# Two transformer layers with windowed attention, gated linear recurrence and feed-forward network

A Trainium2 kernel in raw Bass, and a series of changes to it. Each change is traced through the code, then its result is given.

The kernel holds activations in SBUF at fixed offsets and runs `DEPTH` layers, each engine with its own program and its own `Fori` loops, ordered only by counting semaphores. The pool engine splits each weight tile into `WH` and `WL`, and PE forms each projection in three passes. In `head_round`, sixteen steps interleave a head's projection quarters, eight attention blocks of the pair with the same number and the recurrence of the head before it. ACT copies each query block into `QB`, evacuates projections and applies the exponentials, while DVE does the softmax statistics, the recurrence factors and the norms. Several buffers share bytes on purpose: `GH` lies over `OF`, `GL` over `GATE`, and `AH` over `QF`.

## The inputs

The reference program's inputs, by name, type and shape:

~~~text
x: float32 [1, 1024, 1024]
positions: int32 [1, 1024]
norm1_g: float32 [2, 1024]
w_in: float32 [2, 1024, 4864]
q_norm_g: float32 [2, 64]
k_norm_g: float32 [2, 64]
sinks: float32 [2, 8]
lb_logits: float32 [2, 512]
hg_norm_g: float32 [2, 128]
w_branch_a: float32 [2, 512, 1024]
w_branch_b: float32 [2, 512, 1024]
w_out: float32 [2, 1024, 1024]
norm2_g: float32 [2, 1024]
w_up: float32 [2, 1024, 5632]
conv_w: float32 [2, 3, 2816]
conv_b: float32 [2, 2816]
w_down: float32 [2, 2816, 1024]
~~~

## The kernel

This version passes the check below. Parts that the changes do not touch are left out, as marked.

~~~python
import concourse.bass as bass
import concourse.mybir as mybir
import numpy as np
F32 = mybir.dt.float32
F32R = mybir.dt.float32r
I32 = mybir.dt.int32
U8 = mybir.dt.uint8
ALU = mybir.AluOpType
ACT = mybir.ActivationFunctionType
AX = mybir.AxisListType
ds = bass.ds
P = 128
SEQ, D, DEPTH = 1024, 1024, 2
CHUNK, HD, NQ, NKV = 64, 64, 8, 2
ROT = HD // 4
NH = 4
DFF = 2816
EPS = 1e-6
THETA = 500000.0
NEG = -1e30
HALF = SEQ // 2
NB = SEQ // P
KT = D // P
FT = DFF // P
PAIRS = NQ // 2
COL_K, COL_V = 512, 640
COL_HQ, COL_HF, COL_HI, COL_HG, COL_GA, COL_GB = 768, 1280, 1792, 2304, 2816, 3840
PG1, PG2, PHG, PLB, PQG, PKG, PCW, PCB = 0, 8, 16, 17, 21, 22, 23, 89
NROW = 111
POML, PSINK, NPAR = 111, 115, 123
C_ID, C_ONES, C_BLK, C_ROT, C_MASK, C_FREQ, C_LEV = 0, 128, 256, 384, 512, 896, 897
NCONST = C_LEV + 7 * P
LEVELS = (0, 32, 16, 8, 4, 2, 1)
W_QK, W_HEAD, W_MERGE, W_OUT, W_FFN, W_LAYER = 0, 6, 22, 46, 54, 120
O_HEAD, O_MERGE, O_OUT, O_FFN, O_LAYER = 6, 22, 54, 62, 194
B_PRO, B_NORM1, B_QK, B_HEAD, B_NORM2, B_LAYER = 18, 0, 2, 24, 128, 130
HG_USES = 12
HEAD_USES = 2 * HG_USES + 2
CONST_LOADS, PARAM_LOADS = 16 * 3, 16 * 11 * DEPTH
HIDDEN_GROUPS = FT // 2
MERGED = [(j, half) for half in range(2) for j in range(KT - 1)] + [(KT - 1, half) for half in range(2)]
TINY = 2.0 ** -63
# ... lines 43 to 71 left out
    def __init__(self, eng, sem, rnd, size):
        self.eng, self.sem, self.base, self.size, self.n = eng, sem, rnd * size, size, 0
    def __call__(self, ins):
        self.n += 1
        ins.then_inc(self.sem, 1)
        self.eng.wait_ge(self.sem, self.base + self.n)
    def end(self):
        assert self.n == self.size, (self.sem, self.n, self.size)
def apart(eng, sem):
    eng.wait_ge(sem, 1)
def taken_before(l, o, par):
    return 1 + l * O_LAYER + o - par
def taken(l, o, par, half):
    return taken_before(l, o, par) + half + 1
def used(l, w, n):
    return 8 * (l * W_LAYER + w) + n
def use(l, b):
    return B_PRO + l * B_LAYER + b
def qk_sum_use(i):
    return B_QK + 2 + 2 * max(2 * i - 1, 0)
def qk_rotate_use(i):
    return B_QK + 2 + 2 * min(2 * i + 2, 9)
def head_use(t):
    return B_HEAD + 2 + HEAD_USES * t
def token_major_use(t):
    return B_HEAD + HEAD_USES * t
def halves(t, c):
    return t.rearrange("p (b two c) -> p b two c", two=2, c=c)
def build(nc, A, out):
# ... lines 101 to 104 left out
    def at(name, off, shape, dt=F32):
        return nc.alloc_sbuf_tensor_at(name, [P] + list(shape), dt, offset=off)
    XT = at("x_t", R1, [KT, SEQ])
    MG = at("merged", R1, [KT, SEQ])
    KF = at("k_feat", R1, [P + SEQ])
    VT = at("v_tok", R1 + 4608, [NB + 1, P])
    CUM = at("cum", R1 + 9216, [SEQ])
    QS = at("hg_q", R1 + 13312, [SEQ])
    KK = at("hg_k", R1 + 17408, [SEQ])
    IT = at("hg_i_tok", R1 + 21504, [NB, P])
    TMP = at("evac", R1 + 25600, [SEQ])
    STATE = at("state", R1 + 29696, [5, P])
    EL = at("exp_last", R1 + 32256, [SEQ // CHUNK])
    HH = at("h_hi", R2, [KT, SEQ], F32R)
    HL = at("h_lo", R2 + 32768, [KT, SEQ], F32R)
    XIN = at("x_in", R2, [NB, D])
    AH = at("a_hi", R3, [4, SEQ], F32R)
    AL = at("a_lo", R3 + 16384, [4, SEQ], F32R)
    GH = at("g_hi", R3 + 32768, [4, SEQ], F32R)
    GL = at("g_lo", R3 + 49152, [4, SEQ], F32R)
    QF = at("q_feat", R3, [4, SEQ])
    OF = at("o_feat", R3 + 32768, [4, SEQ])
    GATE = at("gate", R3 + 49152, [4, SEQ])
    QR = [at(f"qk_raw{i}", R3 + x, [SEQ]) for i, x in enumerate((32768, 45056))]
    SQ = [at(f"qk_sq{i}", R3 + x, [SEQ]) for i, x in enumerate((36864, 61440))]
    T2 = at("qk_rotated", R3 + 40960, [SEQ])
    QKR = at("qk_rs", R3 + 28672, [SEQ])
    ROPE = at("rope", R3 + 53248, [2, SEQ])
    NSQ = at("norm_sq", R3 + 32768, [4, HALF])
    NACC = at("norm_sum", R3 + 40960, [SEQ])
    NRS = at("norm_rs", R3 + 45056, [SEQ])
    NHF = at("norm_h", R3 + 49152, [2, HALF])
    ANG = [at(f"ang{i}", R3 + 4096 * i, [SEQ]) for i in range(5)]
    POSI = at("pos_i", R3 + 20480, [SEQ], I32)
    PROW = at("par_rows", R3 + 24576, [2, P])
    LEVF = at("level_f", R3 + 28672, [896])
    OUTB = at("out_rows", R3, [2, D])
    UH = at("u_hi", R3, [2, 2, SEQ], F32R)
    UL = at("u_lo", R3 + 16384, [2, 2, SEQ], F32R)
    CB = at("conv_in", R3 + 32768, [2, SEQ + 2])
    CO = at("conv_out", R3 + 41088, [2, SEQ])
    UF = at("u_f", R3 + 49280, [2, SEQ])
    r = R4
    def more(name, shape, size, dt=F32):
        nonlocal r
        r += size
        return at(name, r - size, shape, dt)
    RAW = more("w_raw", [2, SEQ], 8192)
    WH = more("w_hi", [2, SEQ], 8192, F32R)
    WL = more("w_lo", [2, SEQ], 8192, F32R)
    CONST = more("consts", [C_LEV], 3616)
    LEVM = more("level_masks", [7, P], 896, U8)
    PARA = more("par_all", [DEPTH, NPAR], 992)
    PAR = more("par", [NPAR], 512)
    SA = at("sig", r, [2, SEQ])
    E = more("decay", [3, HALF], 6144)
    ST = more("s_t", [4, P], 2048)
    QE = more("q_decayed", [HALF], 2048)
    KE = more("k_decayed", [HALF], 2048)
    QB = more("q_block", [P], 512)
    PR = more("probs", [2, 2 * P], 2048)
    PT = more("probs_t", [4, P], 2048)
    GA = [at(f"gates_{i}", x, [1, SEQ]) for i, x in enumerate((R1, R1 + 4096, R1 + 25600, r - 4096))]
    STAT = more("stats", [16], 64)
    SMALL = more("small", [32], 128)
    assert r <= 229344, r
    IDENT, ONES = CONST[:, C_ID:C_ID + P], CONST[:, C_ONES:C_ONES + P]
    FREQ = CONST[:, C_FREQ:C_FREQ + 1]
    BLK, ROTM = CONST[:, C_BLK:C_BLK + P], CONST[:, C_ROT:C_ROT + P]
    G = [nc.alloc_psum_tensor(f"gemm{i}", [P, 512], F32) for i in range(4)]
    SC = nc.alloc_psum_tensor("scores", [P, 512], F32)
    PX = nc.alloc_psum_tensor("probs_x", [P, 512], F32)
    SM = [nc.alloc_psum_tensor(f"small_ps{i}", [P, 512], F32) for i in range(2)]
    XS = nc.dram_tensor("x_spill", [P, KT, SEQ], F32, kind="Internal")
    RS = nc.dram_tensor("rope_spill", [P, 2, SEQ], F32, kind="Internal")
# ... lines 180 to 249 left out
    def _(sp):
# ... lines 251 to 267 left out
        for b in range(2):
            sp.dma_start(XIN[:, 4 * b:4 * b + 4, :], x_rows[:, 4 * b:4 * b + 4, :]).then_inc(s_xin[b], 16)
        def load(l, w, slot, parts, waited=False):
            assert len(parts) == 3
            if not waited:
                apart(sp, s_mg)
                sp.wait_ge(s_rawfree, l * W_LAYER + w + 1)
            for dst, src in parts:
                sp.dma_start(dst, src).then_inc(s_raw[slot], 16)
        def columns(l, w, slot, name, col):
            dst = RAW[:, slot, :].rearrange("p (k c) -> p k c", k=KT)
            src = A[name][l].rearrange("(k p) n -> p k n", p=P)
            load(l, w, slot, [(dst[:, a:b, :], src[:, a:b, ds(col, P)]) for a, b in ((0, 3), (3, 6), (6, 8))])
# ... lines 281 to 300 left out
            def branches(w, slot, j):
                dst = RAW[:, slot, :].rearrange("p (k c) -> p k c", k=KT)
                wa = A["w_branch_a"][l].rearrange("(g t p) n -> g p t n", g=2, t=PAIRS)
                wb = A["w_branch_b"][l].rearrange("(k p) n -> p k n", p=P)
                load(l, w, slot, [(dst[0:HD, 0:4, :], wa[0][:, :, ds(j * P, P)]),
                                  (dst[HD:P, 0:4, :], wa[1][:, :, ds(j * P, P)]),
                                  (dst[:, 4:8, :], wb[:, :, ds(j * P, P)])])
# ... lines 308 to 327 left out
            def up(g, w):
                for i in range(2):
                    columns(l, w + 2 * i, 0, "w_up", (2 * g + i) * P)
                    columns(l, w + 2 * i + 1, 1, "w_up", (2 * g + i) * P + DFF)
            def down(g, w):
                for h in range(2):
                    dst = RAW[:, h, :].rearrange("p (k n) -> p k n", k=2)
                    src = A["w_down"][l].rearrange("(k p) n -> p k n", p=P)
                    c = h * HALF
                    load(l, w + h, h, [(dst[:, 0:1, :], src[:, ds(2 * g, 1), c:c + HALF]),
                                    (dst[:, 1:2, 0:256], src[:, ds(2 * g + 1, 1), c:c + 256]),
                                    (dst[:, 1:2, 256:HALF], src[:, ds(2 * g + 1, 1), c + 256:c + HALF])])
# ... lines 340 to 348 left out
        for b in range(NB):
            sp.wait_ge(s_sr, use(DEPTH, 2 * b + 1) + 1)
            sp.dma_start(out_rows[b], OUTB[:, b % 2, :]).then_inc(s_out[b % 2], 16)
        for i in range(2):
# ... lines 353 to 358 left out
        def split(w, slot):
            pool.wait_ge(s_raw[slot], 24 * (w - slot) + 48)
            pool.tensor_tensor(WH[:, slot, :], RAW[:, slot, :], ONES[:, 0:1].to_broadcast([P, SEQ]),
                               ALU.mult).then_inc(s_whi, 1)
            pool.wait_ge(s_whi, w + 1)
            pool.tensor_tensor(WL[:, slot, :], RAW[:, slot, :], WH[:, slot, :].bitcast(F32),
                               ALU.subtract).then_inc(s_split, 1)
            pool.wait_ge(s_split, w + 1)
            pool.tensor_tensor(SMALL[:, 2:3], SMALL[:, 0:1], SMALL[:, 1:2], ALU.add).then_inc(s_rawfree, 1)
# ... lines 368 to 375 left out
    def _(pe):
        pe.wait_ge(s_const, CONST_LOADS)
        pe.wait_ge(s_params, PARAM_LOADS)
        for b in range(B_PRO):
            if b >= 2:
                pe.wait_ge(s_sr, b - 1)
            bank = SM[b % 2]
            if b < 2:
# ... lines 384 to 392 left out
        def small(l, b, par):
            pe.wait_ge(s_sr, use(l, b) - 1)
            return SM[par]
        def passes(slot, xh, xl, half, weights, dst, marks, part=None):
            steps = [(a, x, k) for k in range(len(weights))
                     for a, x in ((WH, xh), (WH, xl), (WL, xh))]
            total = len(steps)
            lo, hi = (0, total) if part is None else (part * total // 2, (part + 1) * total // 2)
            for n in range(lo, hi):
                a, x, k = steps[n]
                mm = pe.matmul(dst, a[:, slot, weights[k]], x(k, half), start=(n == 0),
                               stop=(n == total - 1))
                if (n + 1) * marks % total == 0:
                    mm.then_inc(s_gemm, 1)
        def moving(t):
            return lambda k, half: t[:, k, half * HALF:(half + 1) * HALF]
        whole = [slice(k * P, (k + 1) * P) for k in range(KT)]
        def tile(l, w, slot, o, par, half, part=None):
            if part in (None, 0) and half == 0:
                pe.wait_ge(s_split, l * W_LAYER + w + 1)
                pe.wait_ge(s_taken[par], taken_before(l, o, par))
            passes(slot, moving(HH), moving(HL), half, whole, G[2 * par + half][:, :], 4, part)
        def norm_sum(l, n, b):
            for half in range(2):
                pe.wait_ge(s_acc, (2 * l + n) * 14 + 7 * (half + 1))
                bank = small(l, b + half, half)
                pe.matmul(bank[:, :], ONES, NACC[:, half * HALF:(half + 1) * HALF],
                          start=True, stop=True).then_inc(s_sw, 1)
        def qk_sum(l, i):
            for half in range(2):
                bank = small(l, qk_sum_use(i) + half, half)
                pe.wait_ge(s_qkq, l * 10 + 2 * i + half + 1)
                pe.matmul(bank[:, :], BLK, SQ[i % 2][:, half * HALF:(half + 1) * HALF],
                          start=True, stop=True).then_inc(s_sw, 1)
        def qk_rotate(l, i):
            pe.wait_ge(s_qkn, l * 5 + i + 1)
            for half in range(2):
                bank = small(l, qk_rotate_use(i) + half, half)
                pe.matmul(bank[:, :], ROTM, QR[i % 2][:, half * HALF:(half + 1) * HALF],
                          start=True, stop=True).then_inc(s_sw, 1)
        def to_token_major(l, b, src):
            for half in range(2):
                bank = small(l, b + half, half)
                for i in range(4):
                    c = (4 * half + i) * P
                    mm = pe.transpose(bank[:, i * P:(i + 1) * P], src[:, c:c + P], IDENT)
                mm.then_inc(s_sw, 1)
        def att_scores(l, t, m):
            pe.wait_ge(s_qb, (4 * l + t) * 8 + m + 1)
            for h in range(2):
                rows = slice(h * HD, (h + 1) * HD)
                if h == 1:
                    pe.wait_ge(s_as, 2 * ((4 * l + t) * 8 + m) + 1)
                pe.matmul(SC[:, h * 192:(h + 1) * 192], QB[rows, :],
                          KF[rows, m * P + CHUNK:(m + 2) * P], start=True, stop=True).then_inc(s_as, 1)
        def att_transpose(l, t, m):
            pe.wait_ge(s_ap, (4 * l + t) * 8 + m + 1)
            for n in range(4):
                mm = pe.transpose(PX[:, n * P:(n + 1) * P], PR[:, n // 2, (n % 2) * P:(n % 2 + 1) * P],
                                  IDENT)
            mm.then_inc(s_at, 1)
        def att_values(l, t, m):
            pe.wait_ge(s_ac, (4 * l + t) * 8 + m + 1)
            for h in range(2):
                rows = slice(h * HD, (h + 1) * HD)
                for kb in range(2):
                    mm = pe.matmul(PX[rows, 0:P], VT[:, m + kb, rows], PT[:, 2 * h + kb, :],
                                   start=(kb == 0), stop=(kb == 1))
            mm.then_inc(s_ao, 1)
        def hg_step(l, t, step):
# ... lines 463 to 466 left out
            def product(n, lhs, rhs):
                bank = small(l, b + n, n % 2)
                for i in range(4):
                    c = slice(i * P, (i + 1) * P)
                    mm = pe.matmul(bank[:, c], lhs[:, c], rhs[:, c], start=True, stop=True)
                mm.then_inc(s_sw, 1)
# ... lines 473 to 484 left out
            if s == 6:
                pe.wait_ge(s_sr, use(l, token_major_use(t) + 1) + 1)
                pe.wait_ge(s_sr, use(l, b + 7) + 1)
                for q in range(2):
                    bank = small(l, b + 8 + q, q)
# ... lines 490 to 499 left out
            if s == 7:
                pe.wait_ge(s_sr, use(l, b + 6) + 1)
                pe.wait_ge(s_qe, rnd * 2 + half + 1)
                bank = small(l, b + 10, 0)
                for c in range(8):
                    cols = slice(c * CHUNK, (c + 1) * CHUNK)
                    pe.matmul(bank[:, cols], IT[:, 4 * half + c // 2, :],
                              ST[:, c // 2, (c % 2) * CHUNK:(c % 2 + 1) * CHUNK], start=True, stop=False)
                    n = 8 * half + c
                    pe.wait_ge(s_state, rnd * 16 + n + 1)
                    mm = pe.matmul(bank[:, cols], STATE[:, n % 5, :], QE[:, cols], start=False, stop=True)
                    if c < 7:
                        mm.then_inc(s_stu, 1)
                mm.then_inc(s_sw, 1)
        def hg_norm_sum(l, t, half):
            pe.wait_ge(s_osq, (4 * l + t) * 2 + half + 1)
            bank = small(l, head_use(t) + HG_USES * half + 11, 1)
            pe.matmul(bank[:, :], ONES, QE[:, :], start=True, stop=True).then_inc(s_sw, 1)
        def head_round(l, t, fresh, behind):
            for u in range(16):
                i, half, part = u // 4, u // 2 % 2, u % 2
                tile(l, 4 * t + (W_HEAD + i), i % 2, 4 * t + (O_HEAD + i), i % 2, half, part)
                if fresh:
                    if not behind and u == 1:
                        qk_sum(l, 4)
                        qk_rotate(l, 3)
                    if not behind and u == 5:
                        qk_rotate(l, 4)
                    if u % 2 == 0:
                        att_scores(l, t, u // 2)
                    else:
                        att_transpose(l, t, u // 2)
                if behind:
                    if u == 8:
                        hg_norm_sum(l, t - 1, 0)
                    hg_step(l, t - 1, u)
                if fresh and u % 2 == 1:
                    att_values(l, t, u // 2)
            if behind:
                hg_norm_sum(l, t - 1, 1)
            if fresh:
                o = 4 * t + (O_HEAD + 1)
                pe.wait_ge(s_taken[1], taken(l, o, 1, 1))
                to_token_major(l, token_major_use(t), TMP)
        with pe.Fori(0, DEPTH) as l:
            norm_sum(l, 0, B_NORM1)
            for w in range(6):
                for half in range(2):
                    if w == 0:
                        pe.wait_ge(s_hlo, (2 * l) * 16 + 8 * (half + 1))
                    tile(l, w, w % 2, w, w % 2, half)
                    if w == 1 and half == 0:
                        pe.wait_ge(s_taken[0], taken(l, 0, 0, 1))
# ... lines 553 to 561 left out
            def branches(w, slot, o):
                pe.wait_ge(s_split, l * W_LAYER + w + 1)
                for i, (xh, xl) in enumerate(((AH, AL), (GH, GL))):
                    pe.wait_ge(s_taken[i], taken_before(l, o + i, i))
                    for half in range(2):
                        passes(slot, moving(xh), moving(xl), half, whole[4 * i:4 * i + 4],
                               G[2 * i + half][:, :], 2)
# ... lines 569 to 587 left out
            norm_sum(l, 1, B_NORM2)
            def up(w, o, wait_h=False):
                for i in range(4):
                    for half in range(2):
                        if wait_h and i == 0:
                            pe.wait_ge(s_hlo, (2 * l + 1) * 16 + 8 * (half + 1))
                        tile(l, w + i, i % 2, o + i, i % 2, half)
# ... lines 595 to 622 left out
    def _(act):
# ... lines 624 to 629 left out
        act.wait_ge(s_lbx, 1)
        f(SMALL[:, 8:16], SMALL[:, 8:16], ACT.Exp).then_inc(s_lbx, 1)
        def cols(half):
            return slice(half * HALF, (half + 1) * HALF)
        def evac(l, w, o, par, half, dst, func=ACT.Copy, n=None, **kw):
            act.wait_ge(s_gemm, used(l, w, 4 * (half + 1) if n is None else n))
            f(dst, G[2 * par + half][:, :], func, **kw).then_inc(s_taken[par], 1)
        def rsqrt(x, done, n, dst=None):
            dst = x if dst is None else dst
            f(dst, x, ACT.Ln).then_inc(done, 1)
            act.wait_ge(done, 2 * n + 1)
            f(dst, dst, ACT.Exp, scale=-0.5).then_inc(done, 1)
        def norm(l, n):
            r0 = 2 * l + n
            for half in range(2):
                for j in range(KT):
                    i = half * KT + j
                    if half == 0:
                        if n == 0:
                            act.wait_ge(s_x, l * KT + j + 1)
                        else:
                            act.wait_ge(s_taken[j % 2], taken(l, O_OUT + j, j % 2, 1))
                    if j >= 4 or half == 1:
                        k = i - 4
                        act.wait_ge(s_acc, r0 * 14 + 7 * (k // KT) + max(k % KT, 1))
                    f(NSQ[:, i % 4, :], XT[:, j, cols(half)], ACT.Square).then_inc(s_sq, 1)
            for half in range(2):
                act.wait_ge(s_sr, use(l, (B_NORM1, B_NORM2)[n] + half) + 1)
                rsqrt(NRS[:, cols(half)], s_sd, r0 * 2 + half)
            for i in range(2 * KT):
                act.wait_ge(s_h, r0 * 16 + i + 1)
                f(HH[:, i % KT, cols(i // KT)], NHF[:, i % 2, :], ACT.Copy).then_inc(s_hhi, 1)
        def qk_rsqrt(l, i):
            for half in range(2):
                act.wait_ge(s_sr, use(l, qk_sum_use(i) + half) + 1)
                rsqrt(SQ[i % 2][:, cols(half)], s_qks, l * 10 + 2 * i + half, QKR[:, cols(half)])
        def q_block(l, t, m):
            f(QB[:, :], QF[:, ds(t * 1, 1), m * P:(m + 1) * P] if not isinstance(t, int)
              else QF[:, t:t + 1, m * P:(m + 1) * P], ACT.Copy).then_inc(s_qb, 1)
        def att_exp(l, t, m):
            act.wait_ge(s_am, (4 * l + t) * 8 + m + 1)
            for h in range(2):
                f(PR[:, h, CHUNK:], PR[:, h, CHUNK:], ACT.Exp, bias=STAT[:, 4 + h:5 + h],
                  scale=HD ** -0.5, accum_out=STAT[:, 8 + h:9 + h])
            f(STAT[:, 10:12], STAT[:, 6:8], ACT.Exp).then_inc(s_ae, 1)
        def hg_exp(l, t, half, n):
            rnd = (4 * l + t) * 2 + half
            sub = (0, 1, 2, 3, 4, 5, 5, 6)[n]
            act.wait_ge(s_sub, rnd * 7 + sub + 1)
            if n == 6:
                f(QE[:, :], CUM[:, cols(half)], ACT.Exp).then_inc(s_exp, 1)
            else:
                x = KE[:, :] if n == 5 else E[:, (n if n < 5 else 5) % 3, :]
                f(x, x, ACT.Exp).then_inc(s_exp, 1)
        def hg_step(l, t, step):
            half, s = step // 8, step % 8
            for n in {0: (2,), 1: (3,), 2: (4, 5, 6), 3: (7,)}.get(s, ()):
                hg_exp(l, t, half, n)
            if half == 0 and s in (6, 7):
                hg_exp(l, t, 1, s - 6)
            if s == 7:
                act.wait_ge(s_sr, use(l, head_use(t) + HG_USES * half + 10) + 1)
                f(QE[:, :], (OF[:, ds(t, 1), cols(half)]), ACT.Square).then_inc(s_osq, 1)
        def hg_norm(l, t, half):
            act.wait_ge(s_sr, use(l, head_use(t) + HG_USES * half + 11) + 1)
            rsqrt(KE[:, :], s_osd, (4 * l + t) * 2 + half)
        def head_round(l, t, fresh, behind):
            if fresh:
                q_block(l, t, 0)
            for u in range(16):
                if not fresh and u in (5, 9, 13):
                    i = u // 4 - 1
                    for half in range(2):
                        evac(l, W_MERGE + i, O_MERGE + i, i % 2, half, GA[i][:, 0, cols(half)], ACT.Sigmoid)
                if fresh and u in (5, 9):
                    i = u // 4 - 1
                    w, o = 4 * t + (W_HEAD + i), 4 * t + (O_HEAD + i)
                    for half in range(2):
                        if i == 0:
                            evac(l, w, o, 0, half, GATE[:, ds(t, 1), cols(half)], ACT.Silu)
                        else:
                            evac(l, w, o, 1, half, TMP[:, cols(half)])
                if fresh and u % 2 == 0:
                    att_exp(l, t, u // 2)
                    if u < 14:
                        q_block(l, t, u // 2 + 1)
                    if not behind and u == 2:
                        qk_rsqrt(l, 4)
                if behind:
                    if u == 8:
                        hg_norm(l, t - 1, 0)
                    hg_step(l, t - 1, u)
            if behind and not fresh:
                for half in range(2):
                    evac(l, W_MERGE + 3, O_MERGE + 3, 1, half, GA[3][:, 0, cols(half)], ACT.Sigmoid)
                hg_norm(l, t - 1, 1)
            if fresh:
                w, o = 4 * t + (W_HEAD + 2), 4 * t + (O_HEAD + 2)
                for half in range(2):
                    evac(l, w, o, 0, half, QS[:, cols(half)], ACT.Silu)
                for half in range(2):
                    act.wait_ge(s_gemm, used(l, w + 1, 4 * (half + 1)))
                    f(KK[:, cols(half)], G[2 + half][:, :], ACT.Sigmoid, scale=-1.0)
                    f(CUM[:, cols(half)], G[2 + half][:, :], ACT.Sigmoid).then_inc(s_taken[1], 1)
                if behind:
                    hg_norm(l, t - 1, 1)
                act.wait_ge(s_clamp, 4 * l + t + 1)
                f(CUM[:, :], CUM[:, :], ACT.Ln, bias=LBCUR[:, 0:1], scale=LBCUR[:, 1:2]).then_inc(s_ln, 1)
                act.wait_ge(s_cum, 4 * l + t + 1)
                f(EL[:, :], CUM[:, CHUNK - 1::CHUNK], ACT.Exp).then_inc(s_el, 1)
                for n in range(2):
                    hg_exp(l, t, 0, n)
        LBCUR = STAT[:, 14:16]
        with act.Fori(0, DEPTH) as l:
            norm(l, 0)
            act.wait_ge(s_sp, 32 * l + 32)
            for half in range(2):
                evac(l, 0, 0, 0, half, TMP[:, cols(half)])
            for i in range(5):
                w = i + 1
                if i >= 2:
                    act.wait_ge(s_qkd, 5 * l + i - 1)
                for half in range(2):
                    act.wait_ge(s_gemm, used(l, w, 4 * (half + 1)))
                    f(SQ[i % 2][:, cols(half)], G[2 * (w % 2) + half][:, :], ACT.Square).then_inc(s_qkq, 1)
                    f(QR[i % 2][:, cols(half)], G[2 * (w % 2) + half][:, :], ACT.Copy).then_inc(s_taken[w % 2], 1)
                if i < 4:
                    qk_rsqrt(l, i)
            act.wait_ge(s_qkd, 5 * l + 2)
            head_round(l, 0, True, False)
            with act.Fori(1, NH) as t:
                head_round(l, t, True, True)
            head_round(l, NH, False, True)
            with act.Fori(1, KT // 2) as jj:
                for h in range(2):
                    w, o = 6 * jj + (W_MERGE + 3 * h), 8 * jj + (O_MERGE + 4 * h)
                    act.wait_ge(s_mg, 8 * l + 2 * jj + (h + 1))
                    for i in range(2):
                        for half in range(2):
                            evac(l, w + i, o + i, i, half, SA[:, i, cols(half)], ACT.Sigmoid)
            for j, half in MERGED:
                if half == 0:
                    act.wait_ge(s_mg, 8 * l + j + 2)
                f(HH[:, j, cols(half)], MG[:, j, cols(half)], ACT.Copy).then_inc(s_mh, 1)
            norm(l, 1)
            def up(g, w, o, buf):
                n = (l * HIDDEN_GROUPS + g) * 2
                for i in range(2):
                    for half in range(2):
                        evac(l, w + 2 * i, o + 2 * i, 0, half, CB[:, i, 2 + half * HALF:2 + (half + 1) * HALF])
                    act.wait_ge(s_co, n + i + 1)
                    f(CO[:, i, :], CO[:, i, :], ACT.Silu).then_inc(s_si, 1)
                    act.wait_ge(s_taken[1], taken(l, o + 2 * i + 1, 1, 1))
                    f(UH[:, buf, i, :], UF[:, i, :], ACT.Copy).then_inc(s_uhi, 1)
            up(0, W_FFN, O_FFN, 0)
            with act.Fori(0, HIDDEN_GROUPS // 2) as p:
# ... lines 786 to 789 left out
    def _(dve):
        tt, ts_, stt, copy = dve.tensor_tensor, dve.tensor_scalar, dve.scalar_tensor_tensor, dve.tensor_copy
        def cols(half):
            return slice(half * HALF, (half + 1) * HALF)
        def over(ap, shape):
            return ap.to_broadcast(shape)
# ... lines 796 to 811 left out
        for i, quarter in enumerate((0.25, 0.0)):
# ... lines 813 to 820 left out
            init(ts_(red[:, :], red[:, :], quarter * 2 * np.pi, 3.1415925, ALU.add, ALU.min))
            ts_(red[:, :], red[:, :], -3.1415925, None, ALU.max).then_inc(s_ang, 1)
        for b in range(2):
            dve.wait_ge(s_sw, b + 1)
            copy(PARA[:, b, 0:NROW], SM[b][:, 0:NROW]).then_inc(s_sr, 1)
        assert DEPTH == 2
        lbs = [PARA[:, l, PLB:PLB + NH] for l in range(DEPTH)]
        dve.wait_ge(s_sr, 2)
        init(tt(SMALL[:, 4:8], lbs[0], lbs[1], ALU.max))
        for l in range(DEPTH):
# ... lines 831 to 844 left out
        for b in range(2, B_PRO):
            j, half = (b - 2) % KT, (b - 2) // KT
            dve.wait_ge(s_sw, b + 1)
            copy(XT[:, j, cols(half)], SM[b % 2][:, :]).then_inc(s_sr, 1)
            if half == 1:
                dve.wait_ge(s_sr, b + 1)
                dve.memset(SMALL[:, 31:32], 0.0).then_inc(s_x, 1)
        init.end()
        def written(l, b):
            dve.wait_ge(s_sw, use(l, b) + 1)
        def norm(l, n, b, gain):
            r0 = 2 * l + n
# ... lines 857 to 866 left out
            for half in range(2):
                written(l, b + half)
                rs = NRS[:, cols(half)]
                ts_(rs, SM[half][:, :], 1.0 / D, EPS, ALU.mult, ALU.add).then_inc(s_sr, 1)
            for half in range(2):
                rs = NRS[:, cols(half)]
# ... lines 873 to 884 left out
        def qk_variance(l, i):
            var = SQ[i % 2]
            for half in range(2):
                written(l, qk_sum_use(i) + half)
                ts_(var[:, cols(half)], SM[half][:, :], 1.0 / HD, EPS, ALU.mult, ALU.add).then_inc(s_sr, 1)
        def qk_norm(l, i):
            st = Steps(dve, d_qk, 5 * l + i, 3)
            gain = PAR[:, PKG:PKG + 1] if i == 0 else PAR[:, PQG:PQG + 1]
            raw, var = QR[i % 2], SQ[i % 2]
            dve.wait_ge(s_qks, 2 * (10 * l + 2 * i + 2))
            rs = QKR[:, :]
            st(stt(var[:, :], var[:, :], -0.5, rs, ALU.mult, ALU.mult))
            st(tt(var[:, :], var[:, :], rs, ALU.mult))
            st(stt(var[:, :], var[:, :], 1.5, rs, ALU.add, ALU.mult))
            dve.wait_ge(s_taken[(i + 1) % 2], taken(l, i + 1, (i + 1) % 2, 1))
            stt(raw[:, :], raw[:, :], gain, var[:, :], ALU.mult, ALU.mult).then_inc(s_qkn, 1)
        def qk_rope(l, i):
# ... lines 902 to 904 left out
            for half in range(2):
                written(l, b + half)
                tt(T2[:, cols(half)], SM[half][:, :], ROPE[:, 1, cols(half)], ALU.mult).then_inc(s_sr, 1)
            dve.wait_ge(s_sr, use(l, b + 2))
            st(tt(raw[:, :], raw[:, :], ROPE[:, 0, :], ALU.mult))
            dst = KF[:, P:] if i == 0 else QF[:, i - 1, :]
            tt(dst, raw[:, :], T2[:, :], ALU.add).then_inc(s_qkd, 1)
        def att_shift(l, t, m):
# ... lines 913 to 922 left out
            st(tt(STAT[:, 6:8], sink, STAT[:, 2:4], ALU.subtract))
            ts_(STAT[:, 4:6], STAT[:, 2:4], -1.0, None, ALU.mult).then_inc(s_am, 1)
            return st
        def att_probs(l, t, m, st):
# ... lines 927 to 936 left out
        def att_split(l, t, m):
            a = (4 * l + t) * 8 + m
            dve.wait_ge(s_ao, a + 1)
            blk = slice(m * P, (m + 1) * P)
            st = Steps(dve, d_split, a, 1)
            st(ts_(AH[:, ds(t, 1), blk], PX[:, 0:P].rearrange("p (o c) -> p o c", o=1), 1.0, None, ALU.mult))
            tt(AL[:, ds(t, 1), blk], PX[:, 0:P].rearrange("p (o c) -> p o c", o=1),
               AH[:, ds(t, 1), blk].bitcast(F32), ALU.subtract).then_inc(s_ad, 1)
        def exponent(l, t, half, n):
            c = LEVELS[n + 1]
            cum, e = halves(CUM[:, cols(half)], c), halves(E[:, n % 3, :], c)
            meet = cum[:, :, 0, c - 1:c].to_broadcast([P, HALF // (2 * c), c])
            tt(e[:, :, 0, :], meet, cum[:, :, 0, :], ALU.subtract)
            tt(e[:, :, 1, :], cum[:, :, 1, :], meet, ALU.subtract).then_inc(s_sub, 1)
        def factor(l, t, half, n):
            rnd = (4 * l + t) * 2 + half
            c = LEVELS[n + 1]
            dve.wait_ge(s_exp, rnd * 8 + (n if n < 5 else 7) + 1)
            e = halves(E[:, n % 3, :], c)
            for two, x in enumerate((KK, QS)):
                ins = tt(e[:, :, two, :], e[:, :, two, :], halves(x[:, cols(half)], c)[:, :, two, :], ALU.mult)
            ins.then_inc(s_fac, 1)
        def states(l, t, half, lo, hi):
            rnd = 4 * l + t
            for m in range(lo, hi + 1):
# ... lines 962 to 971 left out
                if last:
                    if n < 16:
                        dve.wait_ge(s_state, rnd * 16 + n + 1)
                    else:
                        dve.wait_ge(s_state, rnd * 16 + n)
                    dve.memset(SMALL[:, 31:32], 0.0).then_inc(s_sr, 1)
        def hg_step(l, t, step):
            half, s = step // 8, step % 8
# ... lines 980 to 992 left out
            if s == 3:
                exponent(l, t, half, 5)
                dve.wait_ge(s_exp, (rnd * 2 + half) * 8 + 7)
                tt(KE[:, :], KE[:, :], KK[:, cols(half)], ALU.mult).then_inc(s_ket, 1)
                tt(QE[:, :], QE[:, :], QS[:, cols(half)], ALU.mult).then_inc(s_qe, 1)
            if s == 6 and half == 0:
# ... lines 999 to 1002 left out
            if s == 0:
                written(l, b)
                tt(ST[:, :, :], bank3(0), mask(0), ALU.mult).then_inc(s_sr, 1)
            if s < 6:
                written(l, b + s + 1)
                dve.wait_ge(s_sr, use(l, b + s) + 1)
                dve.memset(SMALL[:, 31:32], 0.0)
                dve.copy_predicated(ST[:, :, :], mask(s + 1), bank3((s + 1) % 2)).then_inc(s_sr, 1)
            if s == 5:
                written(l, b + 7)
                copy(KE[:, :], SM[1][:, :]).then_inc(s_sr, 1)
            if s == 6:
                written(l, b + 8)
# ... lines 1016 to 1018 left out
            if s == 7:
# ... lines 1020 to 1022 left out
                ts_(OF[:, ds(t, 1), cols(half)], SM[0][:, :].rearrange("p (o c) -> p o c", o=1),
                    1.0, None, ALU.mult).then_inc(s_sr, 1)
        def hg_variance(l, t, half):
            written(l, head_use(t) + HG_USES * half + 11)
            ts_(KE[:, :], SM[1][:, :], 1.0 / P, EPS, ALU.mult, ALU.add).then_inc(s_sr, 1)
        def hg_norm(l, t, half):
            rnd = (4 * l + t) * 2 + half
            st = Steps(dve, d_hgn, rnd, SIZES["hgn"])
            dve.wait_ge(s_osd, 2 * rnd + 2)
            r3 = lambda x: x.rearrange("p (o c) -> p o c", o=1)
            ke = r3(KE[:, :])
            st(stt(ke, ke, PAR[:, PHG:PHG + 1], OF[:, ds(t, 1), cols(half)], ALU.mult, ALU.mult))
            st(tt(ke, ke, GATE[:, ds(t, 1), cols(half)], ALU.mult))
            st(ts_(GH[:, ds(t, 1), cols(half)], ke, 1.0, None, ALU.mult))
            ins = tt(GL[:, ds(t, 1), cols(half)], ke, GH[:, ds(t, 1), cols(half)].bitcast(F32), ALU.subtract)
            if half == 1:
                ins.then_inc(s_hgd, 1)
            st.end()
        def prepare(l, t, behind):
            rnd = 4 * l + t
            o = 4 * t + (O_HEAD + 3)
            st = Steps(dve, d_prep, rnd, SIZES["prep"])
            st(ts_(STAT[:, 14:15], PAR[:, ds(t + PLB, 1)], 1.0, None, ALU.mult))
            st(ts_(STAT[:, 15:16], PAR[:, ds(t + POML, 1)], 1.0, None, ALU.mult))
            st(dve.memset(STATE[:, 0, :], 0.0))
            dve.memset(SMALL[:, 31:32], 0.0).then_inc(s_state, 1)
            dve.wait_ge(s_taken[1], taken(l, o, 1, 1))
            ts_(CUM[:, :], CUM[:, :], TINY, None, ALU.max).then_inc(s_clamp, 1)
            st(ts_(KK[:, :], KK[:, :], STAT[:, 15:16], None, ALU.mult))
            b = token_major_use(t)
            for half in range(2):
                written(l, b + half)
                copy(IT[:, 4 * half:4 * half + 4, :],
                     SM[half][:, :].rearrange("p (n c) -> p n c", n=4)).then_inc(s_sr, 1)
            if behind:
                hg_norm(l, t - 1, 1)
            dve.wait_ge(s_ln, rnd + 1)
            for n in range(SEQ // CHUNK):
                c = CUM[:, n * CHUNK:(n + 1) * CHUNK]
                ins = dve.tensor_tensor_scan(c, ONES[:, 0:CHUNK], c, 0.0, ALU.mult, ALU.add)
            st(ins)
            dve.memset(SMALL[:, 31:32], 0.0).then_inc(s_cum, 1)
            exponent(l, t, 0, 0)
            exponent(l, t, 0, 1)
            factor(l, t, 0, 0)
            st.end()
        SINKT = SMALL[:, 24:26]
        def head_round(l, t, fresh, behind):
            if fresh:
                st = Steps(dve, d_sink, 4 * l + t, 1)
                st(ts_(SINKT, PAR[:, ds(t + PSINK, 2, step=PAIRS)], 1.0, None, ALU.mult))
            for u in range(16):
                if not behind and u == 1:
                    qk_variance(l, 4)
                    qk_rope(l, 3)
                if not behind and u == 6:
                    qk_rope(l, 4)
                if fresh:
                    if u % 2 == 0:
                        att = att_shift(l, t, u // 2)
                    else:
                        att_probs(l, t, u // 2, att)
                if not behind and u == 2:
                    qk_norm(l, 4)
                if behind:
                    if u == 8:
                        hg_variance(l, t - 1, 0)
                    if u == 9:
                        hg_norm(l, t - 1, 0)
                    hg_step(l, t - 1, u)
                if fresh and u % 2 == 1:
                    att_split(l, t, u // 2)
            if behind:
                hg_variance(l, t - 1, 1)
            if fresh:
                prepare(l, t, behind)
            else:
                hg_norm(l, t - 1, 1)
        with dve.Fori(0, DEPTH) as l:
# ... lines 1102 to 1108 left out
            for half in range(2):
                written(l, B_QK + half)
                ins = copy(VT[:, 1 + 4 * half:5 + 4 * half, :],
                           SM[half][:, :].rearrange("p (n c) -> p n c", n=4))
                ins.then_inc(s_sr, 1)
            dve.wait_ge(s_rl, 16 * l + 16)
            qk_variance(l, 0)
# ... lines 1116 to 1124 left out
            def merge(j, w, o, o_gates, gates):
                for i in range(2):
                    dve.wait_ge(s_taken[i], taken(l, o_gates + i, i, 1))
                    for half in range(2):
                        dve.wait_ge(s_gemm, used(l, w, 4 * i + 2 * (half + 1)))
                        g = gates[i][:, 0, cols(half)]
                        tt(g, g, G[2 * i + half][:, :], ALU.mult).then_inc(s_taken[i], 1)
                dve.wait_ge(s_taken[0], taken(l, o, 0, 1))
                dve.wait_ge(s_taken[1], taken(l, o + 1, 1, 1))
                tt(MG[:, ds(j, 1), :], gates[0][:, :, :], gates[1][:, :, :], ALU.add).then_inc(s_mg, 1)
            def merged_low(n):
                j, half = MERGED[n]
                dve.wait_ge(s_mh, l * 2 * KT + n + 1)
                tt(HL[:, j, cols(half)], MG[:, j, cols(half)], HH[:, j, cols(half)].bitcast(F32),
                   ALU.subtract).then_inc(s_ml, 1)
# ... lines 1140 to 1166 left out
            def up(g, w, o, buf):
# ... lines 1168 to 1184 left out
                st.end()
            def down(w, o, done=False):
                for j in range(KT):
                    par = j % 2
                    for half in range(2):
                        dve.wait_ge(s_gemm, used(l, w + j // 4, 2 * (j % 4) + half + 1))
                        x = XT[:, j, cols(half)]
                        tt(x, x, G[2 * par + half][:, :], ALU.add).then_inc(s_taken[par], 1)
                    if done:
                        dve.wait_ge(s_taken[par], taken(l, o + j, par, 1))
                        dve.memset(SMALL[:, 31:32], 0.0).then_inc(s_x, 1)
# ... lines 1196 to 1203 left out
        for b in range(2 * NB):
            written(DEPTH, b)
            if b % 2 == 0 and b >= 4:
                dve.wait_ge(s_out[b // 2 % 2], 16 * (b // 4))
            copy(OUTB[:, (b // 2) % 2, cols(b % 2)], SM[b % 2][:, :]).then_inc(s_sr, 1)
    block.__exit__(None, None, None)
SIZES = {"init": 33, "att": 6, "hgn": 3, "prep": 5}
_INS = ["x", "positions", "norm1_g", "w_in", "q_norm_g", "k_norm_g", "sinks", "lb_logits", "hg_norm_g",
        "w_branch_a", "w_branch_b", "w_out", "norm2_g", "w_up", "conv_w", "conv_b", "w_down"]
def kernel(**inputs):
# ... lines 1214 to 1217 left out
    for name in _INS + ["consts"]:
        a = constants() if name == "consts" else np.ascontiguousarray(inputs[name])
        arrays[f"in_{name}"] = a
        args[name] = nc.dram_tensor(f"in_{name}", a.shape, mybir.dt.from_np(a.dtype), kind="ExternalInput").ap()
    out = nc.dram_tensor("out_x", (1, SEQ, D), F32, kind="ExternalOutput").ap()
# ... lines 1223 to 1226 left out
~~~

## The check

Each version is built for the chip and then run in the instruction-level simulator with its race detector on. The run must end, and the outputs must be finite and agree with the reference within bounds. A version can fail by a data race (a PSUM bank conflict among them), a semaphore race, a deadlock, NaN or inf, wrong values, a read of memory that it has not written, or a refusal by the build. The simulator fills memory that was never written with NaN and refuses most reads of bytes that still belong to an earlier tile.

## Change 1, to the kernel above

~~~diff
--- before.py
+++ after.py
@@ -516,18 +516,21 @@
             bank = small(l, head_use(t) + HG_USES * half + 11, 1)
             pe.matmul(bank[:, :], ONES, QE[:, :], start=True, stop=True).then_inc(s_sw, 1)
         def head_round(l, t, fresh, behind):
+            quarter = 0
             for u in range(16):
-                i, half, part = u // 4, u // 2 % 2, u % 2
-                tile(l, 4 * t + (W_HEAD + i), i % 2, 4 * t + (O_HEAD + i), i % 2, half, part)
+                if fresh and u % 2 == 0:
+                    att_scores(l, t, u // 2)
+                for _ in range(4 if u == 0 else 0 if u in (7, 14, 15) else 1):
+                    i, half, part = quarter // 4, quarter // 2 % 2, quarter % 2
+                    tile(l, 4 * t + (W_HEAD + i), i % 2, 4 * t + (O_HEAD + i), i % 2, half, part)
+                    quarter += 1
                 if fresh:
                     if not behind and u == 1:
                         qk_sum(l, 4)
                         qk_rotate(l, 3)
                     if not behind and u == 5:
                         qk_rotate(l, 4)
-                    if u % 2 == 0:
-                        att_scores(l, t, u // 2)
-                    else:
+                    if u % 2 == 1:
                         att_transpose(l, t, u // 2)
                 if behind:
                     if u == 8:
@@ -690,11 +693,16 @@
             if s == 7:
                 act.wait_ge(s_sr, use(l, head_use(t) + HG_USES * half + 10) + 1)
                 f(QE[:, :], (OF[:, ds(t, 1), cols(half)]), ACT.Square).then_inc(s_osq, 1)
-        def hg_norm(l, t, half):
-            act.wait_ge(s_sr, use(l, head_use(t) + HG_USES * half + 11) + 1)
-            rsqrt(KE[:, :], s_osd, (4 * l + t) * 2 + half)
-        def head_round(l, t, fresh, behind):
-            if fresh:
+        def hg_norm(l, t, half, part=None):
+            n = (4 * l + t) * 2 + half
+            if part in (None, 0):
+                act.wait_ge(s_sr, use(l, head_use(t) + HG_USES * half + 11) + 1)
+                f(KE[:, :], KE[:, :], ACT.Ln).then_inc(s_osd, 1)
+            if part in (None, 1):
+                act.wait_ge(s_osd, 2 * n + 1)
+                f(KE[:, :], KE[:, :], ACT.Exp, scale=-0.5).then_inc(s_osd, 1)
+        def head_round(l, t, fresh, behind, pair_follows=True):
+            if fresh and not behind:
                 q_block(l, t, 0)
             for u in range(16):
                 if not fresh and u in (5, 9, 13):
@@ -713,6 +721,8 @@
                     att_exp(l, t, u // 2)
                     if u < 14:
                         q_block(l, t, u // 2 + 1)
+                    elif pair_follows:
+                        q_block(l, t + 1, 0)
                     if not behind and u == 2:
                         qk_rsqrt(l, 4)
                 if behind:
@@ -732,9 +742,11 @@
                     f(KK[:, cols(half)], G[2 + half][:, :], ACT.Sigmoid, scale=-1.0)
                     f(CUM[:, cols(half)], G[2 + half][:, :], ACT.Sigmoid).then_inc(s_taken[1], 1)
                 if behind:
-                    hg_norm(l, t - 1, 1)
+                    hg_norm(l, t - 1, 1, 0)
                 act.wait_ge(s_clamp, 4 * l + t + 1)
                 f(CUM[:, :], CUM[:, :], ACT.Ln, bias=LBCUR[:, 0:1], scale=LBCUR[:, 1:2]).then_inc(s_ln, 1)
+                if behind:
+                    hg_norm(l, t - 1, 1, 1)
                 act.wait_ge(s_cum, 4 * l + t + 1)
                 f(EL[:, :], CUM[:, CHUNK - 1::CHUNK], ACT.Exp).then_inc(s_el, 1)
                 for n in range(2):
@@ -757,8 +769,9 @@
                     qk_rsqrt(l, i)
             act.wait_ge(s_qkd, 5 * l + 2)
             head_round(l, 0, True, False)
-            with act.Fori(1, NH) as t:
+            with act.Fori(1, NH - 1) as t:
                 head_round(l, t, True, True)
+            head_round(l, NH - 1, True, True, False)
             head_round(l, NH, False, True)
             with act.Fori(1, KT // 2) as jj:
                 for h in range(2):
@@ -1054,8 +1067,6 @@
                 written(l, b + half)
                 copy(IT[:, 4 * half:4 * half + 4, :],
                      SM[half][:, :].rearrange("p (n c) -> p n c", n=4)).then_inc(s_sr, 1)
-            if behind:
-                hg_norm(l, t - 1, 1)
             dve.wait_ge(s_ln, rnd + 1)
             for n in range(SEQ // CHUNK):
                 c = CUM[:, n * CHUNK:(n + 1) * CHUNK]
@@ -1065,6 +1076,8 @@
             exponent(l, t, 0, 0)
             exponent(l, t, 0, 1)
             factor(l, t, 0, 0)
+            if behind:
+                hg_norm(l, t - 1, 1)
             st.end()
         SINKT = SMALL[:, 24:26]
         def head_round(l, t, fresh, behind):
~~~

The change redistributes the projection quarters over the steps of PE's `head_round`, issues `att_scores` before them, copies the next pair's first `QB` block one round early, splits the scalar `hg_norm`, and moves the vector `hg_norm` below `factor`. Two things are to be checked: whether `QB` is free when `q_block(l, t + 1, 0)` writes it, and whether every `s_taken`, `s_osd` and `s_exp` wait can be met in the new order.

`QB` is read by the two matmuls of `att_scores`. `att_exp(l, t, 7)` waits for the `s_am` mark that `att_shift` raises with the statistics of block 7's scores, so both matmuls are finished when ACT goes on to `q_block(l, t + 1, 0)`. Round 0 adds 9 to `s_qb`, rounds 1 and 2 add 8 each, round 3 adds 7: 32 per layer, with 8t + 1 of them present before round t for t of 1 to 3. `QB` is free and the counts fit. The row of `QF` read early is complete too: `qk_rope(l, 4)`, the last one, is issued on DVE at `u` 6 of round 0, ahead of block 7's `s_am` mark.

PE issues 4 quarters at `u` 0 and one each at 1 to 6 and 8 to 13, 16 in all. Quarters 0 and 4 await evacuations that ACT issues before its own `u` 0. Quarter 8 at `u` 5 awaits ACT's evacuation at its `u` 5, behind block 2, whose scores PE issued at 4. Quarter 12 at 10 awaits the evacuation at 9, behind block 4, issued at 8.

At the tail, ACT's `Ln` and `Exp` of `KE` need from DVE only `hg_variance` and `s_clamp`, both issued there before its `s_ln` wait. `factor` awaits `s_exp` from `hg_exp`, whose `s_cum` and `s_sub` marks precede `factor`. `hg_norm` then finds `s_osd` at `2 * rnd + 2`, so every wait is met.

Verdict: it passes the check.

Result: the version passed the check.

## Change 2, on top of change 1

~~~diff
--- before.py
+++ after.py
@@ -667,8 +667,7 @@
                 act.wait_ge(s_sr, use(l, qk_sum_use(i) + half) + 1)
                 rsqrt(SQ[i % 2][:, cols(half)], s_qks, l * 10 + 2 * i + half, QKR[:, cols(half)])
         def q_block(l, t, m):
-            f(QB[:, :], QF[:, ds(t * 1, 1), m * P:(m + 1) * P] if not isinstance(t, int)
-              else QF[:, t:t + 1, m * P:(m + 1) * P], ACT.Copy).then_inc(s_qb, 1)
+            f(QB[:, :], QF[:, ds(t, 1), m * P:(m + 1) * P], ACT.Copy).then_inc(s_qb, 1)
         def att_exp(l, t, m):
             act.wait_ge(s_am, (4 * l + t) * 8 + m + 1)
             for h in range(2):
@@ -1067,6 +1066,8 @@
                 written(l, b + half)
                 copy(IT[:, 4 * half:4 * half + 4, :],
                      SM[half][:, :].rearrange("p (n c) -> p n c", n=4)).then_inc(s_sr, 1)
+            if behind:
+                hg_norm(l, t - 1, 1)
             dve.wait_ge(s_ln, rnd + 1)
             for n in range(SEQ // CHUNK):
                 c = CUM[:, n * CHUNK:(n + 1) * CHUNK]
~~~

The change writes the `QF` slice in `q_block` as `ds(t, 1)` for every kind of `t`, and adds a guarded `hg_norm(l, t - 1, 1)` call before the `s_ln` wait in `prepare`. Two things are to be checked: whether `ds(t, 1)` selects the intended `QF` row for integer and loop `t`, and whether the `hg_norm` calls in `prepare` leave `KE`, `GH`, `GL` and `s_hgd` as their readers require.

`ds(t, 1)` gives a start of `t` and a length of one row. ACT already names rows so, with the integer 0 and with the loop variable, in `GATE[:, ds(t, 1), cols(half)]`. The `QF` row is the intended one.

In round 1 `prepare` now calls `hg_norm(l, 0, 1)` before the `s_ln` wait and again below `factor`. `OF` and `GH` are both placed at `R3 + 32768` with shape `[4, SEQ]`, so row 0 of one is row 0 of the other. The first call's `s_osd` wait is met, since ACT reaches the `Exp` of `KE` needing nothing from DVE later than `s_clamp`. That call reads `OF` and then writes `GH[:, ds(t, 1), cols(half)]` over the same bytes.

The second call passes the same `s_osd` wait at once. Its first instruction, the `stt` into `ke`, reads `OF[:, ds(t, 1), cols(half)]`, bytes that now belong to `GH`, and the read is refused. A chip would go wrong too: `KE` already holds the gated product and would be scaled again. The second `s_hgd` increment comes only after this read.

Verdict: it reads memory that it has not written, or goes out of bounds.

Result: the version read memory that it had not written, or went out of bounds.

~~~text
RuntimeError: Attempt to read data for sbuf tensor o_feat_68 (id: 25) accessed memory that's potentially conflicting with
  - g_hi_65 (line 106, 
~~~

## Change 3, on top of change 1

~~~diff
--- before.py
+++ after.py
@@ -667,8 +667,7 @@
                 act.wait_ge(s_sr, use(l, qk_sum_use(i) + half) + 1)
                 rsqrt(SQ[i % 2][:, cols(half)], s_qks, l * 10 + 2 * i + half, QKR[:, cols(half)])
         def q_block(l, t, m):
-            f(QB[:, :], QF[:, ds(t * 1, 1), m * P:(m + 1) * P] if not isinstance(t, int)
-              else QF[:, t:t + 1, m * P:(m + 1) * P], ACT.Copy).then_inc(s_qb, 1)
+            f(QB[:, :], QF[:, ds(t, 1), m * P:(m + 1) * P], ACT.Copy).then_inc(s_qb, 1)
         def att_exp(l, t, m):
             act.wait_ge(s_am, (4 * l + t) * 8 + m + 1)
             for h in range(2):
@@ -742,11 +741,9 @@
                     f(KK[:, cols(half)], G[2 + half][:, :], ACT.Sigmoid, scale=-1.0)
                     f(CUM[:, cols(half)], G[2 + half][:, :], ACT.Sigmoid).then_inc(s_taken[1], 1)
                 if behind:
-                    hg_norm(l, t - 1, 1, 0)
+                    hg_norm(l, t - 1, 1)
                 act.wait_ge(s_clamp, 4 * l + t + 1)
                 f(CUM[:, :], CUM[:, :], ACT.Ln, bias=LBCUR[:, 0:1], scale=LBCUR[:, 1:2]).then_inc(s_ln, 1)
-                if behind:
-                    hg_norm(l, t - 1, 1, 1)
                 act.wait_ge(s_cum, 4 * l + t + 1)
                 f(EL[:, :], CUM[:, CHUNK - 1::CHUNK], ACT.Exp).then_inc(s_el, 1)
                 for n in range(2):
~~~

The change uses `ds(t, 1)` for every `QF` slice in `q_block`, and runs both scalar steps of `hg_norm(l, t - 1, 1)` before the `s_clamp` wait. Two things are to be checked: whether the `s_sr`, `s_osd` and `s_clamp` waits can all be met in this order, and whether `KE` keeps the `Exp` result until the vector `hg_norm` after `factor` has read it.

The `s_sr` mark comes from `hg_variance(l, t - 1, 1)`, which DVE issues before `prepare`. It needs PE's `hg_norm_sum`, which awaits the `s_osq` that ACT raised at `u` 15. `Ln` then brings `s_osd` to 2n + 1, the next wait asks for exactly that, and `Exp` makes it 2n + 2. `s_clamp` needs the `s_taken[1]` marks of the `CUM` sigmoids, which precede `hg_norm` on ACT. DVE waits for this half's `s_osd` only below `factor`, so no circle forms.

After the `Exp`, ACT writes `CUM`, `EL` and, in `hg_exp` with n of 0 and 1, slots 0 and 1 of `E`. On DVE the scan writes `CUM`, `exponent` writes the same two slots and `factor` slot 0. `KE` is its own 2048-byte allocation and stays as it was until `hg_norm` reads it. The next round's `hg_step` stands behind `prepare` on the vector queue, which the Trainium skill's page "PSUM — Partial Sum Buffer" gives as strict FIFO. ACT's next write of `KE`, with n of 5, awaits an `s_sub` mark from that round.

Verdict: it passes the check.

Result: the version passed the check.

## Change 4, on top of change 1

~~~diff
--- before.py
+++ after.py
@@ -667,8 +667,7 @@
                 act.wait_ge(s_sr, use(l, qk_sum_use(i) + half) + 1)
                 rsqrt(SQ[i % 2][:, cols(half)], s_qks, l * 10 + 2 * i + half, QKR[:, cols(half)])
         def q_block(l, t, m):
-            f(QB[:, :], QF[:, ds(t * 1, 1), m * P:(m + 1) * P] if not isinstance(t, int)
-              else QF[:, t:t + 1, m * P:(m + 1) * P], ACT.Copy).then_inc(s_qb, 1)
+            f(QB[:, :], QF[:, ds(t, 1), m * P:(m + 1) * P], ACT.Copy).then_inc(s_qb, 1)
         def att_exp(l, t, m):
             act.wait_ge(s_am, (4 * l + t) * 8 + m + 1)
             for h in range(2):
@@ -721,8 +720,6 @@
                     att_exp(l, t, u // 2)
                     if u < 14:
                         q_block(l, t, u // 2 + 1)
-                    elif pair_follows:
-                        q_block(l, t + 1, 0)
                     if not behind and u == 2:
                         qk_rsqrt(l, 4)
                 if behind:
~~~

The change uses `ds(t, 1)` for every `QF` slice in `q_block`, and removes the `q_block(l, t + 1, 0)` call that followed the last `att_exp` of a round. Two things are to be checked: whether `s_qb` reaches the count that `att_scores` awaits in every round, and whether `QB` holds block 0 of pair `t` when the scores for `m` equal to 0 are computed.

ACT now copies block 0 only under `if fresh and not behind:`, and blocks 1 to 7 through `q_block(l, t, u // 2 + 1)`. Round 0 adds 1 + 7 = 8 to `s_qb`. Round 1 is both `fresh` and `behind` and copies no block 0. In the first layer `att_scores(l, 1, 0)` waits for (0 + 1) * 8 + 0 + 1 = 9.

The ninth increment would be round 1's `q_block(l, 1, 1)`. On ACT it stands behind `att_exp(l, 1, 0)`, which waits for `s_am` at 9, and round 0 left that at 8. The ninth `s_am` comes from `att_shift(l, 1, 0)`, whose statistics are taken from that block's scores. Those scores are the matmuls PE holds behind `s_qb`. PE waits for ACT, ACT for DVE and DVE for PE, with `s_qb` fixed at 8.

As to the contents, `QB` still holds block 7 of pair 0 and no line copies block 0 of pair 1. That is a second fault, but the wait stands before the matmul that would read it, so the circle is met first.

Verdict: it deadlocks.

Result: the version deadlocked.

~~~text
DeadlockException: Deadlock detected!
simulate(): machine quiescent with 15 timeline(s) still parked — deadlock:
  Core 0: PE waits for ACT, ACT waits for DVE, DVE waits for PE.
  The program has branches, so an instruction said to be still to come may never run.
  Core 0: PE is stuck at I-2261 (Matmult, kernel.py:446): q_block_ready (Sem132) is 8 and must be >= 9. ACT I-5931 (Activation, kernel.py:670) adds 1 on each pass of its loop, and ACT is stuck in that loop at I-6095; 21 more instructions would add to it.
  Core 0: ACT is stuck at I-6095 (Activation, kernel.py:674): att_shift (Sem134) is 8 and must be >= 9. DVE I-7740 (TensorScalarPtr, kernel.py:934) adds 1 on each pass of its loop, and DVE is stuck in that loop at I-8199; 15 more instructions would add to it.
~~~

## Change 5, on top of change 1

This one passes the check and is taken as given; later changes start from it.

~~~diff
--- before.py
+++ after.py
@@ -667,8 +667,7 @@
                 act.wait_ge(s_sr, use(l, qk_sum_use(i) + half) + 1)
                 rsqrt(SQ[i % 2][:, cols(half)], s_qks, l * 10 + 2 * i + half, QKR[:, cols(half)])
         def q_block(l, t, m):
-            f(QB[:, :], QF[:, ds(t * 1, 1), m * P:(m + 1) * P] if not isinstance(t, int)
-              else QF[:, t:t + 1, m * P:(m + 1) * P], ACT.Copy).then_inc(s_qb, 1)
+            f(QB[:, :], QF[:, ds(t, 1), m * P:(m + 1) * P], ACT.Copy).then_inc(s_qb, 1)
         def att_exp(l, t, m):
             act.wait_ge(s_am, (4 * l + t) * 8 + m + 1)
             for h in range(2):
~~~

## Change 6, on top of change 5

~~~diff
--- before.py
+++ after.py
@@ -1075,8 +1075,6 @@
             exponent(l, t, 0, 0)
             exponent(l, t, 0, 1)
             factor(l, t, 0, 0)
-            if behind:
-                hg_norm(l, t - 1, 1)
             st.end()
         SINKT = SMALL[:, 24:26]
         def head_round(l, t, fresh, behind):
~~~

The change removes the guarded `hg_norm(l, t - 1, 1)` call that stood after `factor` in the vector engine's `prepare`. Two things are to be checked: whether the second half of `GH` and `GL` is written for every head before the merge reads it, and whether `d_hgn` and `s_hgd` reach the counts that later waits expect.

`hg_norm(l, t - 1, 1)` was the line in a fresh round that wrote the second half of row `t - 1` in `GH` and `GL`. The call left in `head_round` stands under `else:` and serves only the last head. For heads 0 to 2 the bytes keep what `OF` and `GATE` put there. The merge reads `GH` only after all head rounds of the layer.

`d_hgn` stops the engine earlier. `Steps` starts from `rnd * size` with `SIZES["hgn"]` of 3 and, after each step, waits on the vector engine for base plus steps. In round 1 of the first layer, at `u` 9, `hg_norm(l, 0, 0)` has `rnd` 0 and raises `d_hgn` to 3. `rnd` 1 belonged to the removed call. In round 2, at `u` 9, `hg_norm(l, 1, 0)` has `rnd` 2 and base 6. Its `s_osd` wait is met, because ACT still issues both halves.

Its first `stt` raises `d_hgn` to 4, and the wait then asks for 7. The increments to 5, 6 and 7 stand behind that wait on the same engine. DVE waits for itself, and the engines that need its later marks stop with it.

Verdict: it deadlocks.

Result: the version deadlocked.

~~~text
DeadlockException: Deadlock detected!
simulate(): machine quiescent with 6 timeline(s) still parked — deadlock:
  Core 0: DVE waits for an instruction of its own.
  The program has branches, so an instruction said to be still to come may never run.
  Core 0: DVE is stuck at I-8713 (RegisterAlu, just before kernel.py:1047): dve_hg_norm (Sem171) is 4 and must be >= 7. DVE I-8705 (TensorScalarPtr, kernel.py:1046) adds 1 on each pass of its loop, and DVE is stuck in that loop at I-8713; 8 more instructions would add to it.
  Core 0: SP is stuck at I-10742 (FusedRegOps, just before kernel.py:276): raw_slot_free (Sem106) is 21 and must be >= 22. PL I-1259 (TensorTensor, kernel.py:367) adds 1 on each pass of its loop, and PL is stuck in that loop at I-1261; 1 more instruction would add to it.
[cut]
~~~

## Change 7, on top of change 5

~~~diff
--- before.py
+++ after.py
@@ -123,6 +123,7 @@
     GH = at("g_hi", R3 + 32768, [4, SEQ], F32R)
     GL = at("g_lo", R3 + 49152, [4, SEQ], F32R)
     QF = at("q_feat", R3, [4, SEQ])
+    QF5 = at("q_feat_5", R3, [5, SEQ])
     OF = at("o_feat", R3 + 32768, [4, SEQ])
     GATE = at("gate", R3 + 49152, [4, SEQ])
     QR = [at(f"qk_raw{i}", R3 + x, [SEQ]) for i, x in enumerate((32768, 45056))]
@@ -438,7 +439,7 @@
                     mm = pe.transpose(bank[:, i * P:(i + 1) * P], src[:, c:c + P], IDENT)
                 mm.then_inc(s_sw, 1)
         def att_scores(l, t, m):
-            pe.wait_ge(s_qb, (4 * l + t) * 8 + m + 1)
+            pe.wait_ge(s_qb, 33 * l + 8 * t + (m + 1))
             for h in range(2):
                 rows = slice(h * HD, (h + 1) * HD)
                 if h == 1:
@@ -667,7 +668,7 @@
                 act.wait_ge(s_sr, use(l, qk_sum_use(i) + half) + 1)
                 rsqrt(SQ[i % 2][:, cols(half)], s_qks, l * 10 + 2 * i + half, QKR[:, cols(half)])
         def q_block(l, t, m):
-            f(QB[:, :], QF[:, ds(t, 1), m * P:(m + 1) * P], ACT.Copy).then_inc(s_qb, 1)
+            f(QB[:, :], QF5[:, ds(t, 1), m * P:(m + 1) * P], ACT.Copy).then_inc(s_qb, 1)
         def att_exp(l, t, m):
             act.wait_ge(s_am, (4 * l + t) * 8 + m + 1)
             for h in range(2):
@@ -700,7 +701,7 @@
             if part in (None, 1):
                 act.wait_ge(s_osd, 2 * n + 1)
                 f(KE[:, :], KE[:, :], ACT.Exp, scale=-0.5).then_inc(s_osd, 1)
-        def head_round(l, t, fresh, behind, pair_follows=True):
+        def head_round(l, t, fresh, behind):
             if fresh and not behind:
                 q_block(l, t, 0)
             for u in range(16):
@@ -720,7 +721,7 @@
                     att_exp(l, t, u // 2)
                     if u < 14:
                         q_block(l, t, u // 2 + 1)
-                    elif pair_follows:
+                    else:
                         q_block(l, t + 1, 0)
                     if not behind and u == 2:
                         qk_rsqrt(l, 4)
@@ -768,9 +769,8 @@
                     qk_rsqrt(l, i)
             act.wait_ge(s_qkd, 5 * l + 2)
             head_round(l, 0, True, False)
-            with act.Fori(1, NH - 1) as t:
+            with act.Fori(1, NH) as t:
                 head_round(l, t, True, True)
-            head_round(l, NH - 1, True, True, False)
             head_round(l, NH, False, True)
             with act.Fori(1, KT // 2) as jj:
                 for h in range(2):
~~~

The change adds `QF5`, a five-row view at the address of `QF`, makes every fresh round end with `q_block(l, t + 1, 0)`, restores the loop to `NH`, and sets the `s_qb` stride to 33 per layer. Two things are to be checked: whether the fifth row's bytes, which belong to `AL`, are written and ordered against that read, and whether `s_qb` matches every threshold in `att_scores`.

Row 4 of `QF5` begins at `R3` + 4 * 4096 = `R3 + 16384`, which is row 0 of `AL`. `att_split` writes that row in round 0, and its read comes in round 3 behind `att_exp(l, 3, 7)`, whose `s_am` mark DVE raises long after. The bytes are written and ordered.

`s_qb` rises by 9 in round 0 and by 8 in rounds 1 to 3, 33 per layer. `att_scores(1, 0, 0)` asks for 34, which is 33 plus `q_block(1, 0, 0)`. The thresholds match.

What decides is the first read through the new name. `qk_rope` writes its result with `dst = KF[:, P:] if i == 0 else QF[:, i - 1, :]`, so row 0 belongs to `QF`. After `act.wait_ge(s_qkd, 5 * l + 2)` ACT runs `q_block(l, 0, 0)`, which reads `QF5[:, ds(t, 1), m * P:(m + 1) * P]`. These bytes still belong to the earlier tensor `QF`, and the simulator refuses the read. Row 4 would break the same rule, but only in round 3. A chip would not be harmed: the addresses and fp32 values agree, and the extra copy in `QB` is overwritten before any score reads it.

Verdict: it reads memory that it has not written, or goes out of bounds.

Result: the version read memory that it had not written, or went out of bounds.

~~~text
RuntimeError: Attempt to read data for sbuf tensor q_feat_5_68 (id: 25) accessed memory that's potentially conflicting with
  - q_feat_67 (line 106, 
~~~
